# A change to a kernel

A Trainium2 kernel in raw Bass. Each change is traced through the code before it is run; then its result is given, and at the end why.

## The inputs

From the reference program:

~~~python
D_MODEL = 2048
BATCH = 1
SEQ = 256
DEPTH = 2
GRID_W = 64
CTX_LEN = 256
N_MIXERS = 2
N_HEADS = 16
N_KV_HEADS = 4
HEAD_DIM = D_MODEL // N_HEADS
KV_GROUP = N_HEADS // N_KV_HEADS
KV_DIM = N_KV_HEADS * HEAD_DIM
QKV_DIM = D_MODEL + 2 * KV_DIM
ROPE_THETA = 10000.0
Q_BLOCK = 128
N_FOURIER_GROUPS = 8
FOURIER_GROUP_DIM = D_MODEL // N_FOURIER_GROUPS
D_FF = 4 * D_MODEL
N_MOD = 6
EPS = 1e-6
N_ATTN_LAYERS = (DEPTH + N_MIXERS - 1) // N_MIXERS
N_FOURIER_LAYERS = DEPTH // N_MIXERS
kernel_name = "hybrid_gqa_fourier_dit_block"
_drawn_inputs = setup_inputs
def setup_inputs(seed: int = 0) -> dict:
    key = jax.random.key(seed)
    ks = jax.random.split(key, 16)
    f32 = jnp.float32
    def normal(k, shape, std):
        return jax.random.normal(k, shape, f32) * std
    return {
        "x": normal(ks[0], (BATCH, SEQ, D_MODEL), 1.0),
        "c": normal(ks[1], (BATCH, D_MODEL), 1.0),
        "ctx": normal(ks[2], (BATCH, CTX_LEN, D_MODEL), 1.0),
        "c_ctx": normal(ks[3], (D_MODEL,), 1.0),
        "ada_w": normal(ks[4], (DEPTH, D_MODEL, N_MOD * D_MODEL), 0.02),
        "ada_b": normal(ks[5], (DEPTH, N_MOD * D_MODEL), 0.05),
        "norm_mix_g": 1.0 + normal(ks[6], (DEPTH, D_MODEL), 0.02),
        "norm_mlp_g": 1.0 + normal(ks[7], (DEPTH, D_MODEL), 0.02),
        "attn_w_qkv": normal(ks[8], (N_ATTN_LAYERS, D_MODEL, QKV_DIM), D_MODEL ** -0.5),
        "attn_q_norm_g": 1.0 + normal(ks[9], (N_ATTN_LAYERS, HEAD_DIM), 0.02),
        "attn_k_norm_g": 1.0 + normal(ks[10], (N_ATTN_LAYERS, HEAD_DIM), 0.02),
        "attn_w_o": normal(ks[11], (N_ATTN_LAYERS, D_MODEL, D_MODEL), D_MODEL ** -0.5),
        "fourier_w_o": normal(ks[12], (N_FOURIER_LAYERS, D_MODEL, D_MODEL), D_MODEL ** -0.5),
        "mlp_w1": normal(ks[13], (DEPTH, D_MODEL, D_FF), D_MODEL ** -0.5),
        "mlp_w2": normal(ks[14], (DEPTH, D_FF, D_MODEL), D_FF ** -0.5),
        "final_norm_g": 1.0 + normal(ks[15], (D_MODEL,), 0.02),
    }
def setup_inputs(seed=0):
    import zlib
    import numpy as np
    out = dict(_drawn_inputs(seed))
    spreads = {}
    factors = {'norm_mix_g': 8.0,
     'norm_mlp_g': 2.786,
     'attn_q_norm_g': 8.0,
     'attn_k_norm_g': 8.0,
     'final_norm_g': 2.774}
    for name, (base, spread) in spreads.items():
        noise = np.random.default_rng([zlib.crc32(name.encode()), seed]).standard_normal(out[name].shape)
        drawn = base * np.exp(spread * noise) if base else spread * noise
        out[name] = __import__('jax').numpy.asarray(drawn.astype(out[name].dtype))
    for name, factor in factors.items():
        out[name] = (out[name] * factor).astype(out[name].dtype)
    return out
~~~

## The kernel

This version passes the check below. Parts that the changes do not touch are left out, as marked.

~~~python
from contextlib import ExitStack
import numpy as np
import concourse.bass as bass
from concourse import mybir
F32 = mybir.dt.float32
F32R = mybir.dt.float32r
ALU = mybir.AluOpType
ACT = mybir.ActivationFunctionType
AX_X = mybir.AxisListType.X
P = 128
D = 2048
KT = D // P
T = 256
# ... lines 14 to 22 left out
RAW = 3
SPLIT = 4
LOOKAHEAD = 4
QKV = 48
P_WO = (24, 168)
P_UP = (40, 184)
P_DOWN = (104, 248)
# ... lines 30 to 33 left out
COLS = {3: 0, 5: 1, 7: 2, 8: 3}
LAID = {3: 6, 5: 7, 7: 8, 8: 9}
FOURIER_STEPS = (1, 3, 4, 6, 7, 11, 13, 15, 19, 21, 23)
UP_STEPS = {0: (3, 4, 5), 1: (9,)}
# ... lines 38 to 43 stand in the diff
    return {6 * t: (9, t) for t in range(KT)}
# ... lines 45 to 101 left out
BLOCKED = (0, 2)
# ... lines 103 to 107 left out
def ops_at(q):
    return tuple((j, 1) for j in range(8)) if q in BLOCKED else ((0, 2), (2, 2), (4, 2), (6, 1), (7, 1))
def ops_before(q):
    return sum(len(ops_at(p)) for p in range(q))
# ... lines 112 to 125 stand in the diff
    stack = ExitStack()
    base = [(nc.sbuf_base + 31) // 32 * 32]
    def place(name, shape, dt, at):
        return nc.alloc_sbuf_tensor_at(name, shape, dt, offset=at)
    def sb(name, shape, dt=F32):
        at = base[0]
        base[0] += (int(np.prod(shape[1:])) * 4 + 31) // 32 * 32
        return place(name, shape, dt, at)
    x_tm = sb("x_tm", [P, 2, D])
    hh_at = base[0]
    hh = sb("hh", [P, KT, 2, T], F32R)
    xT = place("xT", [P, KT, 2, T], F32, hh_at)[:, :, 1, :]
    h_hi, h_lo = hh[:, :, 0, :], hh[:, :, 1, :]
    shared = base[0]
# ... lines 140 to 151 left out
    mod_col = sb("mod_col", [P, 192])
# ... lines 153 to 158 left out
    ss = sb("ss", [P, 10])
    rstd = sb("rstd", [P, 2, 2])
    ss_in = sb("ss_in", [P, 16])
    rst_in = sb("rst_in", [P, 4, 2])
# ... lines 163 to 168 stand in the diff
            return ada_raw[:, slot, :] if slot < 2 else g_row[:, :]
        return spare[slot - 3][:, :]
# ... lines 171 to 193 left out
    probT = place("probT", [P, 2, 4, T], F32, shared + 24576)
    prob = place("prob", [P, 3, 2 * T], F32, shared + 32768)
    nmax = place("nmax", [P, 32, 4], F32, shared + 38912)
    sum_down = place("sum_down", [P, D], F32, shared + 36864)
# ... lines 198 to 208 stand in the diff
    later_lo = place("later_lo", [P, 2, NC], F32R, ada_raw_at + 8192)
    gated = place("gated", [P, 2, 1024], F32, shared)
    junk = place("junk", [P, 1024], F32, shared + 45056)
    late_row = place("late_row", [P, D], F32, shared + 8192)
# ... lines 213 to 216 left out
    ps = stack.enter_context(nc.psum_tensor("ps", [P, 8, 512], F32))
    def sem(name):
        return stack.enter_context(nc.semaphore(name))
# ... lines 220 to 264 left out
    row_ready = sem("row_ready")
# ... lines 266 to 269 left out
    slice_done = sem("slice_done")
    ada_used = sem("ada_used")
    mod_ready = sem("mod_ready")
# ... lines 273 to 277 left out
    a_ready = sem("a_ready")
# ... lines 279 to 282 left out
    dve_step = sem("dve_step")
# ... lines 284 to 294 left out
    x_blk = sem("x_blk")
# ... lines 296 to 300 left out
    xT_ready = sem("xT_ready")
    hT_ready = sem("hT_ready")
    h16_ready = sem("h16_ready")
    h16_first = sem("h16_first")
    first_shaped = sem("first_shaped")
    hl_ready = sem("hl_ready")
    hl_first = sem("hl_first")
# ... lines 308 to 314 left out
    dft_hi_ready = sem("dft_hi_ready")
# ... lines 316 to 321 stand in the diff
    y_ready = sem("y_ready")
# ... lines 323 to 342 left out
    def w_slot(s):
        for l in range(2):
            i = s - 2 * P_DOWN[l] - 120
# ... lines 346 to 353 stand in the diff
        if q in BLOCKED:
            return j % 2, j // 2, WO_BANKS[j]
        return j // 4, j % 4, 4 * (1 - j // 4) + j % 4
    block = stack.enter_context(nc.Block())
    @block.sync
    def _(sp):
        def load_piece(piece, src):
            if piece >= RAW:
                sp.wait_ge(lo_ready, 2 * (piece - RAW) + 2)
            sp.dma_start(raw[:, piece % RAW, :, :], src).then_inc(raw_in[piece % RAW], 16)
        def load_columns(piece, src):
            if piece >= RAW:
                sp.wait_ge(lo_ready, 2 * (piece - RAW) + 2)
            dst = raw[:, piece % RAW, :, :].rearrange("p h (k n) -> p (h k) n", k=2)
            sp.dma_start(dst, src).then_inc(raw_in[piece % RAW], 16)
        def load_first(piece):
            if piece >= RAW:
                sp.wait_ge(lo_ready, 2 * (piece - RAW) + 2)
            sp.dma_start(raw[:, piece % RAW, :, :], wqkv_first[piece // 3, piece % 3]).then_inc(raw_in[piece % RAW], 16)
        def load_bias(v):
            lay, m = SUMS[v]
            for j in range(4):
                at = m * D + 512 * j
# ... lines 377 to 398 left out
        for b in range(4):
            for q in range(4):
                load_columns(P_WO[0] + 4 * b + q, wo_v[b, q])
                if (b, q) == (0, 3):
                    sp.wait_ge(head_sq_done, 48)
                    load_bias(0)
                if (b, q) == (1, 0):
                    sp.wait_ge(ada_mm, tensor_count(5))
                    spread_row(0, range(4))
        for l in range(2):
# ... lines 409 to 412 left out
            for b in range(16):
                for q in range(4):
                    load_columns(P_UP[l] + 4 * b + q, w1_v[l][b, q])
# ... lines 416 to 422 stand in the diff
        def store(tt, b):
            sp.dma_start(out[0, tt * P:(tt + 1) * P, 512 * b:512 * (b + 1)],
                         y_rows[:, tt, 512 * b:512 * (b + 1)]).then_inc(out_done, 16)
        for b in range(4):
            sp.wait_ge(fin_act, b + 1)
            store(0, b)
        for b in range(2):
            sp.wait_ge(fin_dve, b + 1)
            store(1, b)
            sp.wait_ge(fin_act, 5 + b)
            store(1, 2 + b)
        sp.wait_ge(out_done, 16 * 8)
    @block.gpsimd
    def _(pool):
        def load_start(n):
# ... lines 438 to 441 left out
            if n < 8:
                dst, src = ring(start_slot(n)).rearrange("p (k c) -> p k c", k=8), first_v[n // 4, n % 4 // 2, n % 2]
            else:
                dst, src = ring(start_slot(n)).rearrange("p (k c) -> p k c", k=4), start_v[n // 8, n % 8 // 4, n % 4]
# ... lines 446 to 499 left out
    def _(act):
        def split_hi(s):
            piece = s // 2
            act.wait_ge(raw_in[piece % RAW], 16 * (piece // RAW + 1))
            down = [s - 2 * first for first in P_DOWN if 120 <= s - 2 * first < 128]
            if down and down[0] >= 124:
                act.wait_ge(slice_done, s - 2 * SPLIT + 1 - QKV)
            elif down and down[0] < 122:
                act.wait_ge(slice_done, s - down[0] + 112 - QKV)
            elif down:
                act.wait_ge(ada_used, summed_before(8 * KT if s < 2 * P_UP[1] else 10 * KT))
            elif s >= QKV + SPLIT:
                act.wait_ge(slice_done, s - SPLIT + 1 - QKV)
            elif s >= SPLIT:
                act.wait_ge(prod_done, slot_used(s - SPLIT))
            act.activation(w_slot(s)[0], raw[:, piece % RAW, s % 2, :], ACT.Copy).then_inc(hi_ready, 1)
# ... lines 516 to 519 left out
        for tt in range(2):
# ... lines 521 to 670 left out
        def row_out(i, blocks, bank0):
            for b in blocks:
                act.wait_ge(row_T, row_full(i))
                act.activation(sum_of(i)[:, 512 * b:512 * (b + 1)], ps[:, bank0 + b, :], ACT.Copy).then_inc(row_ready, 1)
# ... lines 675 to 720 left out
        def square_banks(q, j, n):
            tt, nb, bank = bank_at(q, j)
            op, base = ops_at(q).index((j, n)), ops_before(q)
            act.wait_ge(x_blk, 8 * q + j + n)
            if q in BLOCKED:
                if base + op >= 2:
                    act.wait_ge(sq_done, base + max(op - 1, 0))
                part, at = nb, 512 * (op % 2)
            else:
                act.wait_ge(sq_done, base + min(op, 3))
                part, at = op - 2 * tt, 512 * (j % 2) if n == 1 else 0
            if q and part == 0:
                act.wait_ge(root_ready, 2 * (q - 1) + tt + 1)
            act.activation(junk[:, at:at + 512 * n], x_tm[:, tt, 512 * nb:512 * (nb + n)], ACT.Square, scale=D ** -0.5,
                           accum_out=ss[:, 5 * tt + 1 + part:5 * tt + 2 + part]).then_inc(sq_done, 1)
        def root_of(q, tt):
            count, n = ((7, 4), (8, 4))[tt] if q in BLOCKED else ((2, 2), (5, 3))[tt]
            act.wait_ge(sq_done, ops_before(q) + count)
            act.wait_ge(ss_ready, 2 * q + tt + 1)
# ... lines 740 to 750 stand in the diff
                    if k == 0:
                        continue
                    act.wait_ge(first_shaped, q // 2 + 1)
                act.activation(hT[:, i % 4, k, :], ps[:, bank, k * T:(k + 1) * T], ACT.Identity, bias=shift[:, kt:kt + 1],
                               scale=a_col[:, q + 2, kt:kt + 1]).then_inc(hT_ready, 1)
        def scaled(tt, blocks):
            act.wait_ge(inverted, tt + 3)
# ... lines 758 to 774 stand in the diff
                root_of(q, 0)
            if next_first:
                split_hi(next_first)
# ... lines 778 to 780 left out
            if q == 2:
                act.wait_ge(rows_T, LAID[8] - 5)
                act.activation(ada_rows[:, :], ps[:, 2, :], ACT.Copy).then_inc(rows_copied, 1)
            square_banks(q, 7, 1)
            root_of(q, 1)
            if q in BLOCKED:
# ... lines 787 to 816 stand in the diff
                    split_hi(60 + i)
                    if i in (2, 3, 10, 11, 18, 19):
# ... lines 819 to 827 left out
            shift = mod_col[:, 96 * l + 48:96 * l + 64]
# ... lines 829 to 861 left out
            def u_hi(i):
# ... lines 863 to 866 left out
                slot = 2 * (i % 8)
# ... lines 868 to 877 left out
            for s in range(124):
# ... lines 879 to 882 left out
                split_hi(first + s + LOOKAHEAD)
                if l == 0 and s == 88:
                    act.wait_ge(ulo_ready, 18)
# ... lines 886 to 892 stand in the diff
                if l == 1 and s == 80:
# ... lines 894 to 897 left out
    def _(dve):
        def split_lo(s):
            dve.wait_ge(hi_ready, s + 1)
            hi, lo = w_slot(s)
            nc.vector.tensor_tensor(lo, raw[:, s // 2 % RAW, s % 2, :], hi.bitcast(F32), ALU.subtract).then_inc(lo_ready, 1)
        def ada_step(v, t):
            i = KT * v + t
            n = summed_before(i)
            slot = vector_slot(i)
            dve.wait_ge(ada_in[slot], 16 * vector_count(i))
            if t == 0:
                before = {4: 3, 5: 4, 6: 5}.get(v)
                if v == 3:
                    dve.wait_ge(ada_mm, folded(2))
                if before in GATES:
                    dve.wait_ge(gate_T, GATES[before] + 1)
                if before in ROWS:
                    dve.wait_ge(row_T, row_full(before))
                if before in LAID:
                    dve.wait_ge(rows_T, LAID[before] - 5)
                elif before in COLS:
                    dve.wait_ge(col_T, COLS[before] + 1)
                if v == 7:
                    dve.wait_ge(ulo_ready, 22)
            if n > 0:
                dve.wait_ge(ada_used, n)
            col = silu[:, t, 0:1]
            if t == 0:
                ins = nc.vector.tensor_scalar(sum_of(v)[:, :], ring(slot), col, None, ALU.mult)
            else:
                ins = nc.vector.scalar_tensor_tensor(sum_of(v)[:, :], ring(slot), col, sum_of(v)[:, :],
                                                     ALU.mult, ALU.add)
            ins.then_inc(ada_used, 1)
# ... lines 931 to 958 left out
        def step(ins):
            ins.then_inc(dve_step, 1)
            steps[0] += 1
            dve.wait_ge(dve_step, steps[0])
# ... lines 963 to 968 left out
        for tt in range(2):
# ... lines 970 to 1087 left out
        for i, (dst, w) in enumerate(((bias_col[:, 0:96], 96), (bias_col[:, 96:192], 96), (misc[:, 32:96], 64))):
# ... lines 1089 to 1209 left out
        def gate_banks(q, j, n):
            tt, nb, bank = bank_at(q, j)
            cols = slice(512 * nb, 512 * (nb + n))
# ... lines 1213 to 1221 left out
            if j == 0:
                if q == 2:
                    dve.wait_ge(row_ready, row_full(6))
# ... lines 1225 to 1227 left out
            nc.vector.tensor_tensor(buf.rearrange("p (a t) -> p a t", a=n), ps[:, bank:bank + n, :],
                                    (ada_sum if q == 2 else g_row)[:, cols].rearrange("p (a t) -> p a t", a=n), ALU.mult).then_inc(gated_ready, 1)
            dve.wait_ge(gated_ready, ops_before(q) + op + 1)
            nc.vector.tensor_tensor(x_tm[:, tt, cols], x_tm[:, tt, cols], buf, ALU.add).then_inc(x_blk, n)
        def total(q, tt):
            count, n = ((6, 4), (6, 4))[tt] if q in BLOCKED else ((1, 2), (4, 3))[tt]
            dve.wait_ge(sq_done, ops_before(q) + count)
            nc.vector.tensor_reduce(rstd[:, tt, 0:1], ss[:, 5 * tt:5 * tt + n], AX_X, ALU.add).then_inc(ss_ready, 1)
        def invert(q, tt):
            dve.wait_ge(root_ready, 2 * q + tt + 1)
            ins = nc.vector.reciprocal(rstd[:, tt, 1:2], rstd[:, tt, 1:2])
# ... lines 1239 to 1251 stand in the diff
            nc.vector.tensor_tensor(h_lo[:, 2 * i:2 * i + 2, :], hT[:, i % 4], h_hi[:, 2 * i:2 * i + 2, :].bitcast(F32),
# ... lines 1253 to 1259 stand in the diff
            for k in range(2):
                if k == 0:
                    dve.wait_ge(first_shaped, q // 2 + 1)
# ... lines 1263 to 1271 stand in the diff
                total(q, 1)
# ... lines 1273 to 1287 left out
                weigh(0, 0, 2)
# ... lines 1289 to 1299 stand in the diff
            else:
# ... lines 1301 to 1306 left out
            if q == 3:
# ... lines 1308 to 1315 stand in the diff
                    cols = slice(512 * b, 512 * (b + 1))
                    nc.vector.tensor_scalar(y_rows[:, 1, cols], y_rows[:, 1, cols], rstd[:, 1, 1:2], None,
                                            ALU.mult).then_inc(fin_dve, 1)
        def weigh(tt, b, n):
            cols = slice(512 * b, 512 * (b + n))
            if (tt, b) == (0, 0):
                dve.wait_ge(fin_in, 16)
            dve.wait_ge(x_blk, 8 * 3 + 4 * tt + b + n)
# ... lines 1324 to 1349 stand in the diff
                for i in range(20):
                    split_lo(60 + i)
# ... lines 1352 to 1387 left out
            sums = step_slices(l)
# ... lines 1389 to 1405 left out
            def u_lo(i):
                slot = 2 * (i % 8)
                dve.wait_ge(uhi_ready, 32 * l + i + 1)
                nc.vector.tensor_tensor(h_lo[:, slot:slot + 2, :], u[:, 2 * i:2 * i + 2, :],
                                        h_hi[:, slot:slot + 2, :].bitcast(F32), ALU.subtract).then_inc(ulo_ready, 1)
# ... lines 1411 to 1417 left out
            for s in range(124):
                if s % 4 == 0 and s // 4 + 3 < 32:
                    u_lo(s // 4 + 3)
# ... lines 1421 to 1427 stand in the diff
                if l == 0 and s == 60:
# ... lines 1429 to 1433 left out
    def _(pe):
        mm = nc.tensor.matmul
        def three(dst, w_h, w_l, m_h, m_l, start, stop):
            mm(dst, w_h, m_h, start=start, stop=False, skip_group_check=True)
            mm(dst, w_h, m_l, start=False, stop=False, skip_group_check=True)
            return mm(dst, w_l, m_h, start=False, stop=stop, skip_group_check=True)
        def tile_out(bank0, j):
            return ps[:, bank0 + j // 2, (j % 2) * T:(j % 2 + 1) * T]
        def product(r):
# ... lines 1443 to 1450 left out
            hi, lo = (h_hi, h_lo) if tt < 2 else (hc_hi, hc_lo)
            pe.wait_ge(h_ready, 2 * c + 1 + tt // 2)
            tok = slice((tt % 2) * P, (tt % 2 + 1) * P)
            kts = group_tiles(c)
# ... lines 1455 to 1575 left out
        def turn_row(v, blocks, bank0):
            pe.wait_ge(biased, ROWS[v] + 1)
            for b in blocks:
                mm(ps[:, bank0 + b, :], ones[:, :], sum_of(v)[:, 512 * b:512 * (b + 1)], start=True, stop=True).then_inc(row_T, 1)
        def bank_of(tt, nb):
            return ps[:, 4 * (1 - tt) + nb, :]
        def rows_bank(s, k, tt, nb, start, stop, frees=0):
            tok, cols = slice(tt * P, (tt + 1) * P), slice(512 * (nb % 2), 512 * (nb % 2 + 1))
            hi, lo = w_slot(s)
# ... lines 1585 to 1596 left out
        def rows_first(l, first):
            pe.wait_ge(ulo_ready, 32 * l + 1)
            pe.wait_ge(ab_ready, 16 * l + 15)
            for tt in (1, 0):
                if tt == 0:
                    pe.wait_ge(ab_ready, 16 * l + 16)
                for half in range(2):
# ... lines 1604 to 1607 left out
                    if tt == 0:
                        ins.then_inc(slice_done, 1)
        def rows_last(first, tt, nb):
            for k in range(FT - 4, FT):
                s = first + 2 * k + nb // 2
                pe.wait_ge(lo_ready, s + 1)
# ... lines 1614 to 1620 stand in the diff
            for k in range(2):
                f = 2 * i + k
                ins = nc.tensor.transpose(ps[:, bank, k * T + tt * P:k * T + (tt + 1) * P], xn[:, tt, f * P:(f + 1) * P], ident[:, :])
            if tt == 1:
                ins.then_inc(xT_ready, 1)
        def up_slice(l, blk, p):
            s = 2 * P_UP[l] + 8 * blk + p
            pe.wait_ge(lo_ready, s + 1)
# ... lines 1629 to 1635 stand in the diff
                    both = ps[:, bank, :].rearrange("p (a t) -> p a t", a=2)
                    if k and j % 2:
                        mm(ps[:, bank, 0:T], w_lo[:, s % SPLIT, w], h_hi[:, k, :], start=False, stop=False, skip_group_check=True)
# ... lines 1639 to 1643 left out
            ins.then_inc(slice_done, 1)
# ... lines 1645 to 1738 left out
        for n in range(38):
# ... lines 1740 to 1790 left out
            if n in HEADS_AT:
                pe.wait_ge(head_T_out, 6 + HEADS_AT.index(n))
                if n >= 5:
                    pe.wait_ge(o_ready, (n - 3) // 2)
                turn_heads(6 + HEADS_AT.index(n), 7)
# ... lines 1796 to 1851 stand in the diff
                    for k in range(KT):
# ... lines 1853 to 1855 left out
                            early_piece(29 + k // 2)
# ... lines 1857 to 1868 stand in the diff
            def turn_pair(i):
                if i >= 4:
                    pe.wait_ge(hT_ready, hT_count(q, i - 4))
                for tt in range(2):
                    turn_x(q, tt, i, 4 + i % 4)
# ... lines 1874 to 1877 left out
            pe.wait_ge(x_blk, 8 * q + 6)
# ... lines 1879 to 1888 left out
            else:
                pe.wait_ge(mod_ready, COLS[8] + 1)
            pe.wait_ge(x_blk, 8 * q + 8)
            for blk in range(16):
                if blk == 1:
                    pe.wait_ge(hT_ready, hT_count(q, 7))
# ... lines 1895 to 1899 left out
                for p in range(8):
                    if blk == 0:
# ... lines 1902 to 1908 stand in the diff
                        pe.wait_ge(ab_ready, 16 * l + blk)
# ... lines 1910 to 1916 left out
                if l == 0 and blk in (5, 15):
                    pe.wait_ge(mod_ready, COLS[(3, 5)[blk // 15]] + 1)
# ... lines 1919 to 1926 left out
            for tt in range(2):
                for nb in range(4):
                    rows_last(first, tt, nb)
                    if l == 0 and tt == 1 and nb == 0:
                        pe.wait_ge(x_blk, 8 + 4)
# ... lines 1932 to 1934 left out
    stack.close()
def constants():
# ... lines 1937 to 1951 stand in the diff
def kernel(**inputs):
    import numpy as _np
# ... lines 1954 to 1958 left out
    for name in _INS:
# ... lines 1960 to 1966 stand in the diff
    for name, a in zip(("ident", "rope", "dft"), constants()):
        arrays[f"const_{name}"] = a
        args.append(nc.dram_tensor(f"const_{name}", a.shape, _mybir.dt.from_np(a.dtype), kind="ExternalInput").ap())
# ... lines 1970 to 1973 stand in the diff
~~~

## The check

Each version is built for the chip and then run in the instruction-level simulator with its race detector on. The run must end, and the outputs must be finite and agree with the reference within bounds. A version can fail by a data race, a semaphore race, a deadlock, NaN or inf, wrong values, a read of memory that it has not written, or a refusal by the build. The simulator fills memory that was never written with NaN and refuses most reads of bytes that still belong to an earlier tile.

## Change 1, to the kernel above

~~~diff
--- before.py
+++ after.py
@@ -38,6 +38,8 @@
 ADA_AFTER = ((-3, -2, -1, 1, 3, 5, 7, 9), (1, 2, 4, 5, 7, 8, 10, 11), (1, 2, 4, 5, 7, 8, 10, 11))
 ADA_BANK = (6, 7, 6, 7)
 FIRST_ON_VECTOR = (2, 5, 8, 11, 14)
+LINE_BANK = (4, 6, 2, 6)
+MIX_BANK = (0, 4, 2, 6)
 def step_slices(l):
     if l == 0:
         return {(0, 43, 84)[j] + ((12, 12, 11)[j] * t) // 5: (v, t) for j, v in enumerate(UP_STEPS[0]) for t in range(KT)}
@@ -112,14 +114,15 @@
 def full_before(q):
     return sum(4 if p in BLOCKED else 7 for p in range(q))
 def norm_count(q, tt, b):
-    return (0, 7, 15)[q] + 4 * tt + b + 1 - (q in BLOCKED and tt == 1 and b > 1)
+    return 7 * (q // 2) + 4 * tt + b + 1 - (tt == 1 and b > 1)
 def hT_count(q, i):
-    return 16 * q + 2 * i + 2 - (q // 2 + 1 if q in BLOCKED else 1)
+    return 16 * (q // 2) + 2 * i + 2 - (q // 2 + 1)
 def row_count(v, b):
     return 4 * ROWS[v] + b + 1
 def row_full(v):
     return row_count(v, 3)
 V_C, V_CC, V_MIX, V_MLP = 0, 16, 32, 64
+TOKENS = np.concatenate([np.arange(P), np.arange(T - 1, P - 1, -1)])
 N_MISC = 96
 def layer_block(nc, x, c, ctx_in, c_ctx, ada_w, ada_b, norm_mix_g, norm_mlp_g, w_qkv, q_g, k_g, w_o,
                 fourier_w, w1, w2, final_g, ident_in, rope_in, dft_in, out):
@@ -163,6 +166,7 @@
     q_rs = sb("q_rs", [P, HEADS, 2])
     a_col = sb("a_col", [P, 6, KT])
     eps_col = sb("eps_col", [P, 2])
+    ends = sb("ends", [P, 4, 2])
     assert base[0] <= nc.sbuf_usable_end, base[0]
     def ring(slot):
         if slot < 3:
@@ -198,11 +202,13 @@
     def sum_of(v):
         return {7: sum_down, 8: g_row}.get(v, ada_sum)
     u = place("u", [P, FT, T], F32, shared)
-    z_hi = place("z_hi", [P, 2, 2, 2, P + 2], F32R, shared)
-    z_lo = place("z_lo", [P, 2, 2, 2, P + 2], F32R, shared + 8192)
-    dft = place("dft", [P, 2, 3 * T], F32, shared + 16384)
-    dft_hi = place("dft_hi", [P, 2, 3 * T], F32R, shared + 22528)
-    dft_lo = place("dft_lo", [P, 2, 3 * T], F32R, shared + 28672)
+    z_hi = place("z_hi", [P, 2, 4, 2, P + 2], F32R, shared + 35072)
+    z_lo = place("z_lo", [P, 2, 4, 2, P + 2], F32R, shared + 8192)
+    dft = place("dft", [P, 2, 3 * T], F32, shared + 16640)
+    dft_hi = place("dft_hi", [P, 2, 3 * T], F32R, shared + 22784)
+    dft_lo = place("dft_lo", [P, 2, 3 * T], F32R, shared + 28928)
+    x0 = place("x0", [P, 2, D], F32R, shared + 49152)
+    x1 = place("x1", [P, 4, 2, 512], F32R, hh_at + 16384)
     late_hi = place("late_hi", [P, 2, NC], F32R, hh_at)
     late_lo = place("late_lo", [P, 2, NC], F32R, hh_at + 8192)
     later_hi = place("later_hi", [P, 2, NC], F32R, ada_raw_at)
@@ -316,6 +322,12 @@
     dft_ready = sem("dft_ready")
     z_mm = sem("z_mm")
     zhi_ready = sem("zhi_ready")
+    z_padded = sem("z_padded")
+    xs_hi = sem("xs_hi")
+    xs_lo = sem("xs_lo")
+    token_scale = sem("token_scale")
+    pos_hi = sem("pos_hi")
+    pos_lo = sem("pos_lo")
     z_ready = sem("z_ready")
     y_mm = sem("y_mm")
     yhi_ready = sem("yhi_ready")
@@ -346,8 +358,24 @@
             if 0 <= i < SPLIT:
                 return late_hi[:, i, :] if i < 2 else later_hi[:, i - 2, :], late_lo[:, i, :] if i < 2 else later_lo[:, i - 2, :]
         return w_hi[:, s % SPLIT, :], w_lo[:, s % SPLIT, :]
-    def z_bank(g, nt):
-        return ps[:, 2 * (g % 2) + nt, 0:2 * P + 4].rearrange("p (a n) -> p a n", a=2)
+    def split_part(n):
+        if n < 2:
+            cols = slice(1024 * n, 1024 * (n + 1))
+            return x_tm[:, 0, cols], x0[:, 0, cols], x0[:, 1, cols]
+        if n == 2:
+            return x_tm[:, 1, 0:1024].rearrange("p (b c) -> p b c", b=2), x1[:, 0:2, 0, :], x1[:, 0:2, 1, :]
+        return x_tm[:, 1, 512 * (n - 1):512 * n], x1[:, n - 1, 0, :], x1[:, n - 1, 1, :]
+    def lines_of(kt):
+        return ps[:, LINE_BANK[kt // 4] + kt % 4 // 2, (kt % 2) * T:(kt % 2 + 1) * T]
+    def lines_split(kt):
+        return lines_of(kt).rearrange("p (h n) -> p h n", h=2)[:, :, 1:P]
+    def mixed(q):
+        return ps[:, MIX_BANK[q]:MIX_BANK[q] + 2, :].rearrange("p a (g n) -> p a g n", g=2)
+    def y_moves(q, part):
+        src = mixed(q)
+        dst = part[:, 4 * q:4 * q + 4, :].rearrange("p (g a) t -> p a g t", a=2)
+        return ((dst[:, :, :, 0:P], src[:, :, :, 0:P]), (dst[:, 0, :, P:T], src[:, 1, :, 1:P + 1]),
+                (dst[:, 1, :, P:T], src[:, 0, :, 1:P + 1]), (dst[0:1, :, :, P:T], src[0:1, :, :, 1:P + 1]))
     def turned_bank(m):
         return 3 if m >= 5 and m % 2 else 6
     def bank_at(q, j):
@@ -416,7 +444,7 @@
                     if b == (12, 15)[l] and q % 2:
                         spread_row((4, 9)[l], (q - 1, q))
                 if b == 5:
-                    sp.wait_ge(xT_ready, 16 * l + 8)
+                    sp.wait_ge(xT_ready, 8 * l + 8)
                     load_bias((4, 9)[l])
             for k in range(FT):
                 load_piece(P_DOWN[l] + k, w2_v[l][k])
@@ -740,11 +768,11 @@
             act.activation(rstd[:, tt, 1:2], ss[:, 5 * tt + n:5 * tt + n + 1], ACT.Sqrt,
                            bias=rstd[:, tt, 0:1]).then_inc(root_ready, 1)
         def modulate(q, i, bank, shift, gained):
-            act.wait_ge(xT_ready, 8 * q + i + 1)
+            act.wait_ge(xT_ready, 4 * q + i + 1)
             if i == 0:
                 act.wait_ge(a_ready, gained)
-            if 8 * q + i >= 4:
-                act.wait_ge(hl_ready, 8 * q + i - 3)
+            if 4 * q + i >= 4:
+                act.wait_ge(hl_ready, 4 * q + i - 3)
             for k in range(2):
                 kt = 2 * i + k
                 if i == 0 and q in BLOCKED:
@@ -758,17 +786,46 @@
             for b in blocks:
                 cols = slice(512 * b, 512 * (b + 1))
                 act.activation(y_rows[:, tt, cols], y_rows[:, tt, cols], ACT.Copy, scale=rstd[:, tt, 1:2]).then_inc(fin_act, 1)
+        def raise_x(n):
+            src, hi, _ = split_part(n)
+            act.wait_ge(x_blk, 8 + (2, 4, 6, 7, 8)[n])
+            if n >= 2:
+                act.wait_ge(slice_done, 2 * P_DOWN[0] - QKV + (120 if n == 2 else 128))
+            act.activation(hi, src, ACT.Copy).then_inc(xs_hi, 1)
+        def scale_lines(tt):
+            act.wait_ge(token_scale, tt + 1)
+            act.activation(dft_hi[:, tt, 0:T], dft[:, tt, 0:T], ACT.Copy, scale=rstd[:, tt, 1:2]).then_inc(pos_hi, 1)
+        def raise_z(q):
+            if q >= 2:
+                act.wait_ge(y_mm, q - 1)
+            for i in range(4):
+                kt = 4 * q + i
+                if i % 2 == 0:
+                    act.wait_ge(z_mm, 2 * q + i // 2 + 1)
+                act.activation(z_hi[:, q % 2, i, :, 1:P], lines_split(kt), ACT.Copy, scale=a_col[:, 3, kt:kt + 1]).then_inc(zhi_ready, 1)
+        def raise_y(q):
+            act.wait_ge(y_mm, q + 1)
+            for n, (dst, src) in enumerate(y_moves(q, h_hi)):
+                if n == 3:
+                    act.wait_ge(yhi_ready, 4 * q + 3)
+                act.activation(dst, src, ACT.Copy).then_inc(yhi_ready, 1)
         def stage_end(q, next_first):
             if q not in BLOCKED:
                 square_banks(q, 0, 2)
+                if q == 1:
+                    raise_x(0)
                 square_banks(q, 2, 2)
                 root_of(q, 0)
                 if q == 1:
+                    raise_x(1)
+                    scale_lines(0)
                     act.wait_ge(rows_T, LAID[7] - 5)
                     act.activation(ada_rows[:, :], ps[:, 7, :], ACT.Copy).then_inc(rows_copied, 1)
                 if q == 3:
                     scaled(0, range(4))
                 square_banks(q, 4, 2)
+                if q == 1:
+                    raise_x(2)
                 square_banks(q, 6, 1)
             else:
                 square_banks(q, 6, 1)
@@ -787,30 +844,27 @@
                 act.wait_ge(inverted, q // 2 + 1)
                 act.activation(xn[:, 1, 512:1024], x_tm[:, 1, 512:1024], ACT.Copy, scale=rstd[:, 1, 1:2]).then_inc(xn_act, 1)
             if q == 1:
-                row_out(6, range(2), 0)
+                scale_lines(1)
+                raise_x(3)
+                raise_x(4)
+                row_out(6, range(4), 0)
             if q == 3:
                 scaled(1, range(2, 4))
         for l in range(2):
             if l == 1:
-                shift = mod_col[:, 96:112]
-                for i in range(2):
-                    modulate(1, i, 6 + i % 2, shift, 12)
-                row_out(6, range(2, 4), 2)
-                for g in range(9):
-                    if g < 8:
-                        for nt in range(2):
-                            act.wait_ge(z_mm, 2 * g + nt + 1)
-                            if g >= 2:
-                                act.wait_ge(y_mm, g - 1)
-                            act.activation(z_hi[:, g % 2, nt], z_bank(g, nt), ACT.Copy).then_inc(zhi_ready, 1)
-                    if g + 2 < 8:
-                        modulate(1, g + 2, 6 + g % 2, shift, 12)
-                    if g >= 1:
-                        act.wait_ge(y_mm, g)
-                        act.activation(h_hi[:, 2 * g - 2:2 * g, :], ps[:, 4 + (g - 1) % 2, :].rearrange("p (a t) -> p a t", a=2),
-                                       ACT.Copy, scale=1.0 / T).then_inc(yhi_ready, 1)
-                    if 2 <= g < 6:
-                        split_hi(2 * P_WO[1] + g - 2)
+                first = 2 * P_WO[1]
+                raise_z(0)
+                raise_z(1)
+                split_hi(first)
+                split_hi(first + 1)
+                raise_z(2)
+                raise_y(0)
+                raise_z(3)
+                raise_y(1)
+                split_hi(first + 2)
+                split_hi(first + 3)
+                raise_y(2)
+                raise_y(3)
             first = 2 * P_WO[l]
             if l == 0:
                 for i in range(20):
@@ -886,7 +940,7 @@
                     act.dma_start(dft[:, :, :], dft_in.rearrange("(k p) n -> p k n", p=P)).then_inc(dft_in_sem, 16)
                 if l == 0 and s == 104:
                     act.wait_ge(dft_in_sem, 16)
-                    act.activation(dft_hi[:, :, :], dft[:, :, :], ACT.Copy).then_inc(dft_hi_ready, 1)
+                    act.activation(dft_hi[:, :, T:3 * T], dft[:, :, T:3 * T], ACT.Copy).then_inc(dft_hi_ready, 1)
                 if l == 0 and s == 44:
                     act.wait_ge(ulo_ready, 8)
                     act.dma_start(late_row[0:1, :], ada_b[1:2, 2 * D:3 * D]).then_inc(bias_in, 16)
@@ -1239,13 +1293,16 @@
             if q == 3 or q in BLOCKED and tt == 1:
                 ins.then_inc(inverted, 1)
                 dve.wait_ge(inverted, q // 2 + 1 if q in BLOCKED else tt + 3)
+            elif q == 1:
+                ins.then_inc(token_scale, 1)
+                dve.wait_ge(token_scale, tt + 1)
             else:
                 step(ins)
         def normed(q, tt, b):
             cols = slice(512 * b, 512 * (b + 1))
             nc.vector.tensor_scalar(xn[:, tt, cols], x_tm[:, tt, cols], rstd[:, tt, 1:2], None, ALU.mult).then_inc(xn_ready, 1)
         def h_split(q, i):
-            c0 = 8 * q + i
+            c0 = 4 * q + i
             dve.wait_ge(hT_ready, hT_count(q, i))
             nc.vector.tensor_copy(h_hi[:, 2 * i:2 * i + 2, :], hT[:, i % 4]).then_inc(h16_ready, 1)
             dve.wait_ge(h16_ready, c0 + 1)
@@ -1253,7 +1310,7 @@
                                     ALU.subtract).then_inc(hl_ready, 1)
         def first_tile(q):
             shift = mod_col[:, 48 * q + 48:48 * q + 64]
-            dve.wait_ge(xT_ready, 8 * q + 1)
+            dve.wait_ge(xT_ready, 4 * q + 1)
             dve.wait_ge(a_ready, 11 + q)
             nc.vector.tensor_scalar(hT[:, 0, 0, :], ps[:, 4, 0:T], a_col[:, q + 2, 0:1], shift[:, 0:1], ALU.mult,
                                     ALU.add).then_inc(first_shaped, 1)
@@ -1263,9 +1320,40 @@
                 else:
                     dve.wait_ge(hT_ready, hT_count(q, 0))
                 nc.vector.tensor_copy(h_hi[:, k, :], hT[:, 0, k, :]).then_inc((h16_first, h16_ready)[k], 1)
-                dve.wait_ge((h16_first, h16_ready)[k], (q // 2 + 1, 8 * q + 1)[k])
+                dve.wait_ge((h16_first, h16_ready)[k], (q // 2 + 1, 4 * q + 1)[k])
                 nc.vector.tensor_tensor(h_lo[:, k, :], hT[:, 0, k, :], h_hi[:, k, :].bitcast(F32),
                                         ALU.subtract).then_inc((hl_first, hl_ready)[k], 1)
+        def lower_x(n):
+            src, hi, lo = split_part(n)
+            dve.wait_ge(xs_hi, n + 1)
+            nc.vector.tensor_tensor(lo, src, hi.bitcast(F32), ALU.subtract).then_inc(xs_lo, 1)
+        def lower_lines(tt):
+            dve.wait_ge(pos_hi, tt + 1)
+            nc.vector.scalar_tensor_tensor(dft_lo[:, tt, 0:T], dft[:, tt, 0:T], rstd[:, tt, 1:2], dft_hi[:, tt, 0:T].bitcast(F32),
+                                           ALU.mult, ALU.subtract).then_inc(pos_lo, 1)
+        def lower_z(q):
+            if q >= 2:
+                dve.wait_ge(y_mm, q - 1)
+            dve.wait_ge(z_mm, 2 * q + 2)
+            slot, kts = q % 2, slice(4 * q, 4 * q + 4)
+            sums = ps[:, LINE_BANK[q]:LINE_BANK[q] + 2, :].rearrange("p b (i h n) -> p (b i) h n", i=2, h=2)[:, :, :, 0]
+            ends_hi, ends_lo = (z[:, slot].rearrange("p i h n -> p i (h n)")[:, :, 0:2 * P:P] for z in (z_hi, z_lo))
+            step(nc.vector.tensor_tensor(ends[:, :, :], sums, a_col[:, 3, kts].unsqueeze(2).to_broadcast([P, 4, 2]), ALU.mult))
+            step(nc.vector.scalar_tensor_tensor(ends[:, :, 0], mod_col[:, 96 + 4 * q:100 + 4 * q], float(T), ends[:, :, 0], ALU.mult,
+                                                ALU.add))
+            step(nc.vector.tensor_copy(ends_hi, ends[:, :, :]))
+            nc.vector.tensor_tensor(ends_lo, ends[:, :, :], ends_hi.bitcast(F32), ALU.subtract).then_inc(z_ready, 1)
+            for i in range(4):
+                kt = 4 * q + i
+                dve.wait_ge(zhi_ready, kt + 1)
+                nc.vector.scalar_tensor_tensor(z_lo[:, slot, i, :, 1:P], lines_split(kt), a_col[:, 3, kt:kt + 1],
+                                               z_hi[:, slot, i, :, 1:P].bitcast(F32), ALU.mult, ALU.subtract).then_inc(z_ready, 1)
+        def lower_y(q):
+            for n, ((dst, src), (hi, _)) in enumerate(zip(y_moves(q, h_lo), y_moves(q, h_hi))):
+                dve.wait_ge(yhi_ready, 4 * q + (4 if n else 1))
+                if n == 3:
+                    dve.wait_ge(y_ready, 4 * q + 3)
+                nc.vector.tensor_tensor(dst, src, hi.bitcast(F32), ALU.subtract).then_inc(y_ready, 1)
         def stage_end(q, next_first, middle=None):
             if q in BLOCKED:
                 total(q, 0)
@@ -1289,11 +1377,13 @@
             gate_banks(q, 2, 2)
             if q == 3:
                 weigh(0, 2, 2)
+            else:
+                lower_x(0)
             total(q, 0)
             invert(q, 0)
             if q == 1:
-                for b in range(4):
-                    normed(q, 0, b)
+                lower_lines(0)
+                lower_x(1)
             gate_banks(q, 4, 2)
             if q == 3:
                 weigh(1, 0, 2)
@@ -1308,8 +1398,10 @@
                 weigh(1, 3, 1)
             invert(q, 1)
             if q == 1:
-                for b in range(4):
-                    normed(q, 1, b)
+                lower_lines(1)
+                lower_x(2)
+                lower_x(3)
+                lower_x(4)
             else:
                 dve.wait_ge(weighted, 5)
                 for b in range(2):
@@ -1324,26 +1416,25 @@
             nc.vector.tensor_tensor(y_rows[:, tt, cols], x_tm[:, tt, cols], late_row[:, cols], ALU.mult).then_inc(weighted, 1)
         for l in range(2):
             if l == 1:
-                h_split(1, 0)
-                h_split(1, 1)
-                for g in range(9):
-                    if g < 8:
-                        for nt in range(2):
-                            dve.wait_ge(zhi_ready, 2 * g + nt + 1)
-                            nc.vector.tensor_tensor(z_lo[:, g % 2, nt], z_bank(g, nt), z_hi[:, g % 2, nt].bitcast(F32),
-                                                    ALU.subtract).then_inc(z_ready, 1)
-                    if g + 2 < 8:
-                        h_split(1, g + 2)
-                    if g >= 1:
-                        dve.wait_ge(yhi_ready, g)
-                        nc.vector.scalar_tensor_tensor(h_lo[:, 2 * g - 2:2 * g, :],
-                                                       ps[:, 4 + (g - 1) % 2, :].rearrange("p (a t) -> p a t", a=2), 1.0 / T,
-                                                       h_hi[:, 2 * g - 2:2 * g, :].bitcast(F32),
-                                                       ALU.mult, ALU.subtract).then_inc(y_ready, 1)
-                    if 2 <= g < 6:
-                        split_lo(2 * P_WO[1] + g - 2)
-                    if g in (1, 6, 7):
-                        ada_step(8, (1, 6, 7).index(g))
+                first = 2 * P_WO[1]
+                for z in (z_hi, z_lo):
+                    nc.vector.memset(z[:, :, :, :, :].rearrange("p s i h n -> p (s i) (h n)")[:, :, P + 1:P + 3].bitcast(F32), 0.0).then_inc(z_padded, 1)
+                dve.wait_ge(a_ready, 12)
+                lower_z(0)
+                lower_z(1)
+                split_lo(first)
+                split_lo(first + 1)
+                ada_step(8, 0)
+                lower_z(2)
+                lower_y(0)
+                lower_z(3)
+                lower_y(1)
+                split_lo(first + 2)
+                split_lo(first + 3)
+                ada_step(8, 1)
+                lower_y(2)
+                lower_y(3)
+                ada_step(8, 2)
             first = 2 * P_WO[l]
             v = 8
             if l == 0:
@@ -1421,7 +1512,7 @@
                 split_lo(first + s + LOOKAHEAD)
                 if l == 0 and s == 104:
                     dve.wait_ge(dft_hi_ready, 1)
-                    nc.vector.tensor_tensor(dft_lo[:, :, :], dft[:, :, :], dft_hi[:, :, :].bitcast(F32),
+                    nc.vector.tensor_tensor(dft_lo[:, :, T:3 * T], dft[:, :, T:3 * T], dft_hi[:, :, T:3 * T].bitcast(F32),
                                             ALU.subtract).then_inc(dft_ready, 1)
                 if l == 0 and s % 3 == 2 and s // 3 < KT:
                     ada_step(6, s // 3)
@@ -1614,7 +1705,7 @@
                 ins = rows_bank(s, k, tt, nb, False, k == FT - 1, 4 if tt == 1 and nb == 2 and k == FT - 4 else 0)
             ins.then_inc(*((slice_done, 4) if tt == 1 and nb == 3 else (bank_full, 1)))
         def turn_x(q, tt, i, bank, wait_bank=None):
-            if q in BLOCKED and tt == 1 and i // 2 == 1:
+            if tt == 1 and i // 2 == 1:
                 pe.wait_ge(xn_act, q // 2 + 1)
             else:
                 pe.wait_ge(xn_ready, norm_count(q, tt, i // 2))
@@ -1629,7 +1720,7 @@
             for a in range(2):
                 k = 2 * p + a
                 if blk == 0 and p == 0:
-                    pe.wait_ge((hl_first, hl_ready)[a], (l + 1, 16 * l + 1)[a])
+                    pe.wait_ge((hl_first, hl_ready)[a], (l + 1, 8 * l + 1)[a])
                 for j in range(4):
                     bank = 4 * (blk % 2) + j
                     w = slice(512 * a + P * j, 512 * a + P * (j + 1))
@@ -1796,56 +1887,51 @@
         for l in range(2):
             q = 2 * l
             if l == 1:
-                def half_dft(part, k):
-                    return part[:, k, 0:2 * T].rearrange("p (a n) -> p a n", a=2)[:, :, 0:P + 2]
-                def channels(z, g, nt, cs, ct):
-                    return z[:, g % 2, nt, cs, ct:ct + P]
-                def stage1(g):
-                    pe.wait_ge(hl_ready, 8 + g + 1)
-                    if g >= 2:
-                        pe.wait_ge(z_ready, 2 * g - 2)
-                    for nt in range(2):
-                        tok = slice(nt * P, (nt + 1) * P)
-                        for k in range(2):
-                            ins = three(z_bank(g, nt), h_hi[:, 2 * g + k, tok], h_lo[:, 2 * g + k, tok], half_dft(dft_hi, k),
-                                        half_dft(dft_lo, k), k == 0, k == 1)
-                        ins.then_inc(z_mm, 1)
-                def stage2(g):
-                    pe.wait_ge(z_ready, 2 * g + 2)
-                    if g == 0:
-                        pe.wait_ge(row_ready, row_full(6))
-                    if g >= 2:
-                        pe.wait_ge(y_ready, g - 1)
-                    for ct in range(2):
-                        for cs in range(2):
-                            for nt in range(2):
-                                r0 = (0, 2 * T)[cs] if ct == 0 else cs * T
-                                ins = three(ps[:, 4 + g % 2, ct * T:(ct + 1) * T], channels(z_hi, g, nt, cs, ct),
-                                            channels(z_lo, g, nt, cs, ct), dft_hi[:, nt, r0:r0 + T], dft_lo[:, nt, r0:r0 + T],
-                                            ct == 0 and cs == 0 and nt == 0, cs == 1 and nt == 1)
+                def token_part(tt, part, kt):
+                    if tt == 0:
+                        return x0[:, part, kt * P:(kt + 1) * P]
+                    return x1[:, kt // 4, part, (kt % 4) * P:(kt % 4 + 1) * P]
+                def along_tokens(q, tt):
+                    pe.wait_ge(pos_lo, tt + 1)
+                    pe.wait_ge(xs_lo, (q // 2 + 1, (3, 3, 4, 5)[q])[tt])
+                    for i in range(4):
+                        kt = 4 * q + i
+                        ins = three(lines_of(kt), token_part(tt, 0, kt), token_part(tt, 1, kt), dft_hi[:, tt, 0:T], dft_lo[:, tt, 0:T],
+                                    tt == 0 and i % 2 == 0, tt == 1)
+                        if tt == 1 and i % 2:
+                            ins.then_inc(z_mm, 1)
+                def along_channels(q):
+                    pe.wait_ge(z_ready, 5 * q + 5)
+                    lines_hi, lines_lo = (z[:, q % 2].rearrange("p (g k) h n -> p g k (h n)", k=2) for z in (z_hi, z_lo))
+                    for a in range(2):
+                        for part in range(2):
+                            at = T + P * (2 * a + part)
+                            cols, to = ((slice(0, P + 2), slice(0, P + 2)), (slice(P + 2, T + 2), slice(0, P)))[part]
+                            for k in range(2):
+                                ins = three(mixed(q)[:, a, :, to], dft_hi[:, k, at:at + P], dft_lo[:, k, at:at + P],
+                                            lines_hi[:, :, k, cols], lines_lo[:, :, k, cols], part == 0 and k == 0, part == 1 and k == 1)
                     ins.then_inc(y_mm, 1)
-                def turn_pair(i):
-                    if i >= 2:
-                        pe.wait_ge(hT_ready, hT_count(1, i - 2))
-                    for tt in range(2):
-                        turn_x(1, tt, i, 6 + i % 2)
+                pe.wait_ge(x_blk, 8 + 4)
+                along_tokens(0, 0)
+                pe.wait_ge(mod_ready, COLS[7] + 1)
+                along_tokens(1, 0)
                 pe.wait_ge(x_blk, 8 + 6)
                 turn_row(6, range(2), 0)
-                turn_row(6, range(2, 4), 2)
-                pe.wait_ge(mod_ready, COLS[7] + 1)
-                for tt in range(2):
-                    for i in range(2):
-                        turn_x(1, tt, i, 6 + i)
-                pe.wait_ge(row_ready, row_count(6, 1))
+                pe.wait_ge(x_blk, 8 + 8)
+                turn_row(6, range(2, 4), 0)
+                along_tokens(0, 1)
+                along_tokens(1, 1)
+                pe.wait_ge(row_ready, row_full(6))
+                along_tokens(2, 0)
+                along_tokens(2, 1)
                 pe.wait_ge(dft_ready, 1)
-                pe.wait_ge(x_blk, 8 + 8)
-                stage1(0)
-                for g in range(8):
-                    if g + 2 < 8:
-                        turn_pair(g + 2)
-                    if g + 1 < 8:
-                        stage1(g + 1)
-                    stage2(g)
+                pe.wait_ge(z_padded, 2)
+                along_channels(0)
+                pe.wait_ge(z_ready, 10)
+                along_tokens(3, 0)
+                along_tokens(3, 1)
+                for q in range(1, 4):
+                    along_channels(q)
             if l == 0:
                 pe.wait_ge(exp_ready, 32)
                 for b in (1, 2):
@@ -1857,12 +1943,10 @@
                 pe.wait_ge(x_blk, 2)
                 block_last(0)
             else:
-                first = 2 * P_WO[l]
-                pe.wait_ge(z_ready, 16)
-                pe.wait_ge(y_ready, 8)
-                pe.wait_ge(hT_ready, hT_count(1, 7))
                 for b in range(3):
                     for k in range(KT):
+                        if b == 0 and k % 4 == 0:
+                            pe.wait_ge(y_ready, k + 4)
                         for tt in range(2):
                             block_unit(2, 2 * b + tt, k)
                 block_last(2)
@@ -1902,7 +1986,7 @@
                         if 2 <= p < 6:
                             turn_pair(p + 2)
                         if p:
-                            pe.wait_ge(hl_ready, 8 * q + p + 1)
+                            pe.wait_ge(hl_ready, 4 * q + p + 1)
                     up_slice(l, blk, p)
                     t = turns(l).get(8 * blk + p)
                     if t is not None:
@@ -1937,15 +2021,18 @@
     ident = np.eye(P, dtype=np.float32)
     n_freq = HD // 4
     inv = (np.float32(10000.0) ** (-np.arange(n_freq, dtype=np.float32) / np.float32(n_freq))).astype(np.float32)
-    tok = np.arange(T)
+    tok = TOKENS
     row, col = (tok // GRID_W).astype(np.float32), (tok % GRID_W).astype(np.float32)
     ang = np.concatenate([row[:, None] * inv, col[:, None] * inv], axis=1)
     ang = np.repeat(ang, 2, axis=1).astype(np.float64)
     sign = np.where(np.arange(HD) % 2, 1.0, -1.0)[None, :]
     rope = np.stack([np.cos(ang), sign * np.sin(ang)]).astype(np.float32)
-    k = np.outer(np.arange(T), np.arange(T)) % T
-    th = 2.0 * np.pi * k / T
-    dft = np.concatenate([np.cos(th), np.sin(th), -np.sin(th)], axis=1).astype(np.float32)
+    turn = 2.0 * np.pi / T
+    along = np.concatenate([np.cos(turn * (np.outer(tok, np.arange(P + 1)) % T)), np.sin(turn * (np.outer(tok, np.arange(1, P)) % T))], axis=1)
+    lower = np.arange(P)
+    upper = np.concatenate([[P], T - np.arange(1, P)])
+    across = [f(turn * (np.outer(np.arange(T), ch) % T)) * (s / T) for ch in (lower, upper) for f, s in ((np.cos, 1.0), (np.sin, -1.0))]
+    dft = np.concatenate([along, *across], axis=1).astype(np.float32)
     return ident, rope, dft
 _INS = ["x", "c", "ctx", "c_ctx", "ada_w", "ada_b", "norm_mix_g", "norm_mlp_g", "attn_w_qkv", "attn_q_norm_g",
         "attn_k_norm_g", "attn_w_o", "fourier_w_o", "mlp_w1", "mlp_w2", "final_norm_g"]
@@ -1960,7 +2047,9 @@
         a = inputs[name]
         if name == "fourier_w_o":
             a = a.reshape(1, D // T, 2, P, D)
-            a = _np.stack([a[:, :, 0], a[:, :, 1, ::-1]], axis=2).reshape(1, D, D)
+            a = _np.stack([a[:, :, 0], _np.roll(a[:, :, 1, ::-1], 1, axis=2)], axis=2).reshape(1, D, D)
+        if name == "x":
+            a = a[:, TOKENS]
         a = _np.ascontiguousarray(a)
         arrays[f"in_{name}"] = a
         args.append(nc.dram_tensor(f"in_{name}", a.shape, _mybir.dt.from_np(a.dtype), kind="ExternalInput").ap())
@@ -1970,4 +2059,4 @@
     args.append(nc.dram_tensor("out_0", (1, T, D), _mybir.dt.float32, kind="ExternalOutput").ap())
     layer_block(nc, *args)
     r = _run(nc, [arrays], core_ids=[0])
-    return r.results[0]["out_0"]
+    return r.results[0]["out_0"][:, TOKENS]
~~~

### Trace

1. Hunks in order.
   - Constants: `LINE_BANK`, `MIX_BANK`, `TOKENS`. `norm_count` and `hT_count` now count only stages 0 and 2.
   - Buffers: new `ends`. `z_hi`, `z_lo`, `dft`, `dft_hi`, `dft_lo` are moved or resized. New `x0` (shared+49152) and `x1` (hh_at+16384).
   - Semaphores: `z_padded`, `xs_hi`, `xs_lo`, `token_scale`, `pos_hi`, `pos_lo`.
   - Views: `split_part`, `lines_of`, `lines_split`, `mixed`, `y_moves`. `z_bank` goes.
   - Sync: `xT_ready` threshold `8 * l + 8`.
   - Scalar: `modulate` thresholds; `raise_x`, `scale_lines`, `raise_z`, `raise_y`; `stage_end` for q=1; a new l=1 block; `dft_hi` split only on T:3T.
   - Vector: `token_scale` in `invert`; `h_split` and `first_tile` counts; `lower_x`, `lower_lines`, `lower_z`, `lower_y`; a new l=1 block.
   - Tensor: `turn_x` and `up_slice` waits; a new l=1 block with `along_tokens` and `along_channels`; `y_ready` waits inside the output product; an `hl_ready` threshold.
   - Host: DFT table, token order, `fourier_w_o` row order, output order.

2. Bytes of the placed buffers. `z_lo` is 2·4·2·130·4 = 8320, so 8192..16512. `dft` is 16640..22784, `dft_hi` ..28928, `dft_lo` ..35072, `z_hi` 35072..43392, `junk` 45056..49152, `x0` 49152..65536. None of these meet. `sum_down` (36864..45056) does share bytes with `z_hi`. Its consumer chain ends in `mod_ready` for COLS[7], and the lines that produce it are left out. PE waits for it before `along_tokens(1, 0)`, so the ordinary `z_hi` writes for q=1 follow. The order of the pad memset rests on unseen vector lines; nothing printed shows a fault.

3. Is `x0` written over live `u`? It covers u tiles 48..63. `raise_x(0)` waits `x_blk` 10, which comes after the vector engine's gate operations, themselves behind all `u_lo` reads. The scalar engine's own `u_hi` reads are covered too, since each `u_lo` waits for its `uhi_ready`. No conflict there.

4. Is `x1` written over live split tiles? `x1[0:2]` covers h tiles 8..11, holding u tiles 56..59. `raise_x(2)` waits for 120 down slices, which are k 0..59. `x1[2:4]` covers tiles 12..15, holding k 60..63, and waits for 128. Both thresholds match. Later `raise_y(2)` and `raise_y(3)` overwrite `x1` after `y_mm` 3 and 4. `along_tokens(3, 1)` is issued before `along_channels(1)`, and the Trainium skill's tensor-engine page says matmuls complete in program order. Safe.

5. PSUM banks. In stage 1, j 0..3 occupy banks 4..7 and j 4..7 occupy banks 0..3. `x_blk` 12 precedes lines in banks 4,5. `x_blk` 14 precedes `turn_row` in 0,1, and 16 precedes banks 2,3. `row_full(6)` precedes lines of q=2 in banks 2,3. Channels q=0 use 0,1, already evacuated. Lines q=3 reuse 6,7 after `z_ready` 10. Channels q=1 use 4,5, drained by then; q=2 uses 2,3 after `z_ready` 15; q=3 uses 6,7 after 20. The start flag falls on i even, tt 0; the odd tile finds its bits cleared and overwrites, as the PSUM page describes. Banks agree.

6. Mathematics. Along tokens there are cosines 0..128 and sines 1..127. Flat 0 and 128 go to `ends`, and pads sit at flat 129 and 130, so sine 0 is zero. The shift adds T·shift at frequency 0 only. Channel order for the upper half is 128, 255, ..., 129; the host roll of the reversed half gives the same order. Position P+i holds token 255-i = 256-(i+1), taken from column i+1 with swapped halves. Partition 0 is corrected by the fourth move, ordered by `yhi_ready` 4q+3 and `y_ready` 4q+3. The values are right.

7. Counts. Stage 0 gives `xn_ready` 7, and `norm_count(2, 0, 0)` = 8. Stage 0 gives `hT_ready` 15, and `hT_count(2, 0)` = 16. `xT_ready` is 8 per blocked stage and `4 * q` with q=2 is 8. `hl_ready` needs 9 at the first slice of layer 1, which is `8 * l + 1`. All consistent, provided q is 2.

8. Is q still 2 on the tensor engine at that point? The body begins
   `for l in range(2):` / `q = 2 * l` / `if l == 1:`.
   Inside that branch the new code ends with
   `for q in range(1, 4):` / `along_channels(q)`.
   The inner functions take q as a parameter, which shields them, but this `for` stands in the body of `_(pe)` itself. It rebinds the same local name. After trips q=1, 2, 3 the name stays 3. The old loop used `g`, so this is new.

9. Which later lines read it? After `block_last(2)` comes `def turn_pair(i)`, then `pe.wait_ge(x_blk, 8 * q + 6)`, later `pe.wait_ge(x_blk, 8 * q + 8)` and `pe.wait_ge(hl_ready, 4 * q + p + 1)`. The diff shows the stretch from the branch to `def turn_pair` with no reassignment. Four lines before the wait are left out (1874 to 1877) and unchanged; their contents are not known.
   - For l=0, q=0: waits 6 and 8. Right.
   - For l=1, q=3: waits 30 and 32 in place of 22 and 24.
   - `turn_x(3, ...)` and `hT_count(3, ...)` use q//2 = 1, so those do not change.

10. Can `x_blk` reach 30 there? Each stage adds 8: `gate_banks` does `.then_inc(x_blk, n)`, with the counts of `ops_at` summing to 8. Stages 0, 1 and 2 make 24. Values 25 to 32 come only from the vector engine's stage 3, which gates layer 1's down product. That product needs `up_slice` and `rows_first`/`rows_last` from the tensor queue, all behind this wait. So PE waits for 30, while the vector and scalar engines, once past their ready work, wait for matmuls PE never issues. The cycle does not depend on timing.

11. Is anything earlier able to fail first? The handshake of stage 1 runs through: `lower_x(0)` needs `raise_x(0)`, which needs `x_blk` 10, already given. `scale_lines(1)` follows `root_of(1, 1)` and `token_scale` 2. In `lower_z`, the same-engine reads are ordered by `step`. `y_ready` ends at 16 and the product waits at most for 12+4 = 16. No earlier failure appears.

12. Weighing. The Fourier rewrite itself checks out in memory, banks, counts and values. The rebound q makes the tensor engine wait for `x_blk` 30 when at most 24 can exist, on every schedule. The remaining doubt is the four unseen lines and the unseen order around `sum_down`. The forecast is a hang in layer 1 after the Fourier output product.

Verdict before the run: it deadlocks (chance of passing: 4 in 100).

### Result

The version failed with a data race.

~~~text
PsumBankConflict: PSUM bank conflict (core 0): DVE READ(ps) and the earlier Activation READ(ps) both use PSUM bank 4, partitions 0-31, and nothing orders them: the earlier instruction is Activation instruction #709 and engine DVE is only synchronized with Activation instructions through #703.
Prior Instruction I-3051 : ACT Activation out=[dt.float32r@z_hi_108_set+261:[[2080, 128], [130, 2], [1, 127]]] in=[dt.float32@ps_set+2305:[[4096, 128], [128, 2], [1, 127]], 0, dt.float32@a_col_73_set+49:[[96, 128], [1, 1]], 0] func=ActivationFunctionType.Copy  update:S[zhi_ready]++1
Current Instruction I-6201 : DVE TensorTensor wait:S[z_mm]>=2 out=[dt.float32@ends_75_set:[[8, 128], [1, 8]]] in=[dt.float32@ps_set+2048:[[4096, 128], [128, 8]], dt.float32@a_col_73_set+48:[[96, 128], [1, 4], [0, 2]]] op=AluOpType.mult  update:S[dve_step]++1
~~~

## Trying a fix

The message names two unordered reads of PSUM bank 4: ACT's `raise_z(0)` for `kt` 1 (`z_hi` offset 261, `a_col` offset 49) and the first `ends` instruction of `lower_z(0)`. That one reads `sums` across banks 4 and 5 after only `z_mm` 2, which frees ACT too. Change 1 added this wait. Step 11 missed it; reads by two engines collide as well.

The later `kt + 1` waits allow the same overlap, since two tiles share a bank. So does `lower_y`: its first move starts at `yhi_ready` `4 * q + 1` while ACT still reads `mixed(q)`.

DVE must wait for ACT's whole group: `zhi_ready` and `yhi_ready` `4 * q + 4`. The rebound `q` of steps 8 to 10 would then deadlock, so that loop is renamed.

~~~diff
--- before.py
+++ after.py
@@ -1335,5 +1335,5 @@
             if q >= 2:
                 dve.wait_ge(y_mm, q - 1)
-            dve.wait_ge(z_mm, 2 * q + 2)
+            dve.wait_ge(zhi_ready, 4 * q + 4)
             slot, kts = q % 2, slice(4 * q, 4 * q + 4)
             sums = ps[:, LINE_BANK[q]:LINE_BANK[q] + 2, :].rearrange("p b (i h n) -> p (b i) h n", i=2, h=2)[:, :, :, 0]
@@ -1351,5 +1351,5 @@
         def lower_y(q):
             for n, ((dst, src), (hi, _)) in enumerate(zip(y_moves(q, h_lo), y_moves(q, h_hi))):
-                dve.wait_ge(yhi_ready, 4 * q + (4 if n else 1))
+                dve.wait_ge(yhi_ready, 4 * q + 4)
                 if n == 3:
                     dve.wait_ge(y_ready, 4 * q + 3)
@@ -1931,6 +1931,6 @@
                 along_tokens(3, 0)
                 along_tokens(3, 1)
-                for q in range(1, 4):
-                    along_channels(q)
+                for group in range(1, 4):
+                    along_channels(group)
             if l == 0:
                 pe.wait_ge(exp_ready, 32)
~~~

`raise_z(q)` waits for `z_mm` `2 * q + 2` before its last two tiles, so `zhi_ready` `4 * q + 4` also carries the matmuls' completion. No cycle arises: `raise_z` and `raise_y` never wait for DVE's work on their own group. ACT's next group reads other banks, or banks written again only after DVE has finished. With `q` still 2, PE waits for `x_blk` 22 and 24. The main risk is the left-out `WO_BANKS`, whose first banks must be free at `y_ready` 4. Chance of passing: 77 in 100.

The patched version failed with a data race.

~~~text
RaceCondition: Single-core race (core 0)
WRITE(ends_75) without proper synchronization with prior op READ(ends_75) which is DVE instruction #930, but this WRITE is only synchronized with DVE instructions through #929.
Prior Instruction I-6207 : DVE TensorTensor wait:S[dve_step]>=90 out=[dt.float32r@z_lo_109_set:[[2080, 128], [260, 4], [128, 2]]] in=[dt.float32@ends_75_set:[[8, 128], [1, 8]], dt.float32@z_hi_108_set:[[2080, 128], [260, 4], [128, 2]]] op=AluOpType.subtract  update:S[z_ready]++1
Current Instruction I-6217 : DVE TensorTensor wait:S[zhi_ready]>=8 out=[dt.float32@ends_75_set:[[8, 128], [1, 8]]] in=[dt.float32@ps_set+3072:[[4096, 128], [128, 8]], dt.float32@a_col_73_set+52:[[96, 128], [1, 4], [0, 2]]] op=AluOpType.mult  update:S[dve_step]++1
~~~

### A second try, on top of the first

The first try mended the bank conflict: `lower_z(1)` now waits on `zhi_ready` 8. A second fault that it hid now shows.

The message sets the write of `ends` that opens `lower_z(1)` (`a_col` offset 52, `kt` 4) against a read of `ends` by DVE instruction #930, the `ends_lo` subtract that closes the end columns of `lower_z(0)`. DVE is known complete only through #929, the `tensor_copy` waited on by `step`. The subtract increments `z_ready`, which DVE never waits for, while all four groups share one `ends`. Change 1 added that buffer without this wait.

Each later group must wait for the previous group's five `z_ready` increments, `5 * q` in all. That also orders its own increments after those PE counts. `lower_y` has no such scratch buffer.

~~~diff
--- before.py
+++ after.py
@@ -1336,4 +1336,6 @@
                 dve.wait_ge(y_mm, q - 1)
             dve.wait_ge(zhi_ready, 4 * q + 4)
+            if q:
+                dve.wait_ge(z_ready, 5 * q)
             slot, kts = q % 2, slice(4 * q, 4 * q + 4)
             sums = ps[:, LINE_BANK[q]:LINE_BANK[q] + 2, :].rearrange("p b (i h n) -> p (b i) h n", i=2, h=2)[:, :, :, 0]
~~~

Groups 0 to `q - 1` give `z_ready` exactly `5 * q`: one increment for the ends and four for the tiles, all issued by DVE before the wait. It therefore adds no cycle, and the read of `ends` is complete before the next write. Other DVE buffers are reused only behind `y_mm` or `step`. What stays unproved is the end of the Fourier stage: the left-out `WO_BANKS` and the stage 2 lines. Chance of passing: 77 in 100.

The patched version passed the check.

The run confirms the three waits and the renamed loop together; none was tested alone, and the patched version was not run on a chip. The patch cures both faults. It gives up overlap within a group; `5 * q - 4` would already cover the read of `ends`.

Two claims of the tries fail. `raise_y(q)` does wait, through `y_mm`, for `lower_z(q)`; no cycle follows, because `lower_z(q)` does not wait for `raise_y(q)`. DVE buffers are not reused only behind `y_mm` or `step`: `lower_y`'s fourth move rewrites part of `h_lo` behind `y_ready`. The lines of `WO_BANKS` are left out, so that its first banks are free at `y_ready` 4 rests on the run alone.

## Why change 1 failed

The deciding rule is in the Trainium skill's PSUM page: two engines must not access one bank and quadrant together, reads against reads included. The page reports error 1004 and mostly wrong data for such readers, so a chip would be harmed when the reads overlap.

In the passing kernel each `z_bank(g, nt)` was a bank of its own, read by one scalar copy before the vector read. Each bank of y was likewise read by one scalar copy, and the vector read waited for it through `yhi_ready`.

The second fault has its own rule: between two vector instructions like these, the check wants a completed read before a buffer is rewritten, even on one engine. The kernel before the change had no `ends`. The runs do not show whether a chip would suffer from that one; the vector queue is strict FIFO, and four subtractions stand between the read and the write.

The trace in hindsight. Step 5 closed with "Banks agree" after following only which matmul reuses a bank. It never compared scalar reads with vector reads, although `LINE_BANK` and the waits were printed. Step 12's claim that the rewrite checks out in memory and banks is false too: the bank conflict and the reuse of `ends` both stood in printed lines, outside the doubts that it listed.

Step 11 said "In `lower_z`, the same-engine reads are ordered by `step`" and concluded "No earlier failure appears". The conclusion is false, and the first sentence holds only within a group: `step` puts each read of `ends` behind the write before it. The last of the four instructions on `ends`, the `ends_lo` subtract, increments `z_ready`, for which the vector engine did not wait before the next group's write.

Steps 8 to 10 found another defect, and on the printed lines it holds: layer 1 would wait for `x_blk` 30 where stages 0 to 2 give 24. That hang was never run, because the bank conflict stopped the simulator first. The patched version renames the loop variable.

To carry over. When a change packs several tiles into one PSUM bank, or adds a wide read over banks, list every tensor, scalar and vector access per bank and quadrant. Require that semaphores order each pair from two different engines, directly or through other waits, reads included; a shared wait on the producing matmul orders neither reader against the other. For a scratch buffer that each group reuses, also find the wait that covers its last read.
